# A change to a kernel

A Trainium2 kernel in raw Bass. Each change is traced through the code before it is run; then its result is given, and at the end why.

## The inputs

From the reference program:

~~~python
D_MODEL = 1024
BATCH = 1
SEQ = 512
DEPTH = 1
D_MIX = D_MODEL
N_MIXERS = 4
GROUP_W = D_MIX // N_MIXERS
HEAD_DIM = 64
N_HEADS_G = GROUP_W // HEAD_DIM
SSD_STATE = 128
SSD_CONV = 4
SSD_CHUNK = 128
RWKV_DECAY_LORA = 32
RWKV_A_LORA = 32
RWKV_GATE_LORA = 64
RWKV_GN_EPS = 64e-5
GLA_DK = GROUP_W // 2
GLA_HEAD_K = GLA_DK // N_HEADS_G
GLA_GATE_LORA = 16
GLA_GATE_TAU = 16.0
GLA_CHUNK = 64
MLSTM_CONV = 4
MLSTM_CHUNK = 64
N_EXPERTS = 32
TOP_K = 4
D_EXPERT = D_MODEL
SWIGLU_LIMIT = 7.0
SWIGLU_ALPHA = 1.702
EXPERT_BLOCK = 128
PLE_DIM = 256
DEEPNORM_ALPHA = (2 * DEPTH) ** 0.25
DEEPNORM_BETA = (8 * DEPTH) ** -0.25
LN_EPS = 1e-5
NORM_EPS = 1e-5
SSD_SPLITS = (GROUP_W, GROUP_W, SSD_STATE, SSD_STATE, N_HEADS_G)
RWKV_SPLITS = (GROUP_W, GROUP_W, GROUP_W, RWKV_DECAY_LORA, RWKV_A_LORA, RWKV_GATE_LORA)
GLA_SPLITS = (GLA_DK, GLA_DK, GROUP_W, GLA_GATE_LORA, GROUP_W)
MLSTM_SPLITS = (GROUP_W, GROUP_W, GROUP_W, N_HEADS_G, N_HEADS_G, GROUP_W)
DEPTH_2 = 2
def setup_inputs(seed=0):
    out = dict(first_inputs(seed))
    for name, value in second_inputs(seed + 1).items():
        if name != "x":
            out[name + "_2"] = value
    return out
def setup_inputs(seed=0):
    import zlib
    import numpy as np
    out = dict(_drawn_inputs(seed))
    spreads = {}
    factors = {'mlstm_i_b': 8.0,
     'da_lambda_2': 3.295,
     'da_norm_g_2': 21.443,
     'hg_lb_fwd_2': 8.0,
     'hg_lb_bwd_2': 8.0,
     'hg_norm_g_2': 29.585,
     'conv_b_2': 6.618,
     'mem_2': 3.163,
     'w_mem_kv_2': 3.192}
    for name, (base, spread) in spreads.items():
        noise = np.random.default_rng([zlib.crc32(name.encode()), seed]).standard_normal(out[name].shape)
        drawn = base * np.exp(spread * noise) if base else spread * noise
        out[name] = __import__('jax').numpy.asarray(drawn.astype(out[name].dtype))
    for name, factor in factors.items():
        out[name] = (out[name] * factor).astype(out[name].dtype)
    return out
~~~

## The kernel

This version passes the check below. Parts that the changes do not touch are left out, as marked.

~~~python
from contextlib import ExitStack, contextmanager
import numpy as np
import concourse.bass as bass
from concourse import mybir
F32 = mybir.dt.float32
I32 = mybir.dt.int32
F32R = mybir.dt.float32r
ALU = mybir.AluOpType
ACT = mybir.ActivationFunctionType
AX = mybir.AxisListType
P = 128
S = 512
NT = S // P
D = 1024
# ... lines 15 to 17 left out
FF = 2816
FT = FF // P
# ... lines 20 to 46 left out
def constants():
# ... lines 48 to 59 left out
    quad = (s // 4 == t // 4) & (s <= t)
# ... lines 61 to 138 left out
def stage(nc, *names):
    with ExitStack() as ctx:
        sems = [ctx.enter_context(nc.semaphore(n)) for n in names]
# ... lines 142 to 146 left out
def lasting(nc, *names):
    with ExitStack() as ctx:
        sems = [ctx.enter_context(nc.semaphore(n)) for n in names]
# ... lines 150 to 164 left out
class Kit:
    def __init__(self, nc, const, cols):
        self.nc, self.const, self.cols, self.first, self.mu, self.made = nc, const, cols, None, None, 0
        self.spare, self.last_square, self.ahead = None, None, None
    def sb(self, ctx, name, shape, dtype=F32):
        self.made += 1
        return ctx.enter_context(self.nc.sbuf_tensor(f"{name}_{self.made}", shape, dtype))
# ... lines 172 to 179 left out
    def keep_busy(self, out, *widths):
        for n in widths:
            self.nc.tensor.matmul(out[:, 0:n], self.c("ident"), self.c("fwd", P, 0, n), start=True, stop=True)
# ... lines 183 to 194 left out
def split(K, x, high, low):
    nc = K.nc
    with stage(nc, "high_ready", "low_ready") as (block, high_ready, low_ready):
        @block.scalar
        def _(act):
            for k in range(x.shape[1]):
                nc.scalar.activation(high[:, k, :], x[:, k, :], ACT.Copy).then_inc(high_ready, 1)
        @block.vector
        def _(dve):
            for k in range(x.shape[1]):
                dve.wait_ge(high_ready, k + 1)
                nc.vector.tensor_tensor(low[:, k, :], x[:, k, :], high[:, k, :], ALU.subtract).then_inc(low_ready, 1)
def project(K, w, n_tiles, kt, high, low, n, out, residual=None, alpha=1.0, ring=4):
# ... lines 208 to 210 left out
    with ExitStack() as ctx:
        raw = K.sb(ctx, "w_raw", [P, ring, kt * P])
# ... lines 213 to 215 left out
        with stage(nc, *[f"loaded{r}" for r in range(ring)], "high_ready", "low_ready", "product", "taken") as (block, *sems):
            loaded, (high_ready, low_ready, product, taken) = sems[:ring], sems[ring:]
            @block.sync
            def _(sp):
                for r in range(ring):
                    sp.dma_start(raw[:, r, :], w[r]).then_inc(loaded[r], 16)
                if rounds > 1:
                    with sp.Fori(1, rounds) as i:
                        for r in range(ring):
                            sp.wait_ge(low_ready, (i - 1) * ring + (r + 1))
                            sp.dma_start(raw[:, r, :], w[bass.ds(i * ring + r, 1), :, :].rearrange("a p k -> (a p) k")).then_inc(loaded[r], 16)
            @block.scalar
            def _(act):
                def round_of(i, first):
                    for r in range(ring):
# ... lines 231 to 233 left out
                        nc.scalar.activation(wh[:, r, :], raw[:, r, :], ACT.Copy).then_inc(high_ready, 1)
# ... lines 235 to 239 left out
            def _(dve):
# ... lines 241 to 249 left out
                def round_of(i, first):
                    for r in range(ring):
                        dve.wait_ge(high_ready, i * ring + (r + 1))
                        nc.vector.tensor_tensor(wl[:, r, :], raw[:, r, :], wh[:, r, :], ALU.subtract).then_inc(low_ready, 1)
# ... lines 254 to 263 left out
            def _(pe):
                def round_of(i, first):
                    for r in range(ring):
                        pe.wait_ge(high_ready, i * ring + (r + 1))
# ... lines 268 to 273 left out
                        pe.wait_ge(low_ready, i * ring + (r + 1))
# ... lines 275 to 283 left out
def parts_of(K, x, n=S):
# ... lines 285 to 294 left out
        self.K, self.x, self.m, self.mu, self.var, self.sq = K, x, m, mu, var, sq
# ... lines 296 to 305 left out
        self.K.nc.tensor.matmul(self.mu, weight, total, start=True, stop=True).then_inc(self.shift, 1)
# ... lines 307 to 327 left out
def quarter_sums(K, out, sq, weight=None, stop=False):
# ... lines 329 to 332 left out
class Norm:
    def __init__(self, K, x, gain, bias, mu, spare, sq, root, sems, idle, high=None, low=None):
        self.idle = idle
        self.K, self.x, self.gain, self.bias, self.mu, self.spare, self.sq = K, x, gain, bias, mu, spare, sq
        self.root, self.high, self.low = root, high, low
        (self.mean_ready, self.centred, self.squared, self.var_ready, self.root_ready, self.inverse, self.spread,
         self.scaled, self.biased, self.high_ready, self.low_ready) = sems
# ... lines 340 to 350 left out
    def pe_means(self, pe):
        for j in range(DT):
            mm = self.mean_part(j)
        mm.then_inc(self.mean_ready, 1)
    def pe(self, pe, between=None):
        nc, K = self.K.nc, self.K
        nc.tensor.matmul(self.spare[:, 0:P], K.c("ones"), K.c("zeros"), start=True, stop=False)
        K.keep_busy(self.idle, 384)
        for j in range(DT):
            K.keep_busy(self.idle, 192)
# ... lines 361 to 366 left out
            between()
        K.keep_busy(self.idle, 384, 384)
        self.pe_spread(pe)
# ... lines 370 to 376 stand in the diff
        self.pe_spread(pe)
        self.K.keep_busy(self.idle, 384, 384)
    def pe_quarter_mean(self, pe):
        self.K.keep_busy(self.idle, 512)
        pe.wait_ge(self.mean_ready, 1)
# ... lines 382 to 384 left out
        mm.then_inc(self.mean_ready, 1)
    def act_quarter_mean(self, act):
        self.K.nc.scalar.activation(self.root, self.mu[:, 0:P], ACT.Copy).then_inc(self.mean_ready, 1)
    def pe_spread(self, pe):
        nc, K = self.K.nc, self.K
# ... lines 390 to 404 left out
    def act_results(self, act):
        nc = self.K.nc
        for j in range(DT):
# ... lines 408 to 410 left out
            else:
                nc.scalar.activation(self.high[:, j, :], self.x[:, j, :], ACT.Identity, bias=self.bias(j)).then_inc(self.high_ready, 1)
    def act_bias(self, act, j):
        act.wait_ge(self.low_ready, j + 1)
        self.K.nc.scalar.activation(self.x[:, j, :], self.x[:, j, :], ACT.Identity, bias=self.bias(j)).then_inc(self.biased, 1)
    def dve(self, dve, mean_made):
        nc, K, x = self.K.nc, self.K, self.x
        dve.wait_ge(self.mean_ready, 2 if mean_made else 1)
# ... lines 419 to 424 left out
    def act_early(self, act, offset):
        self.K.nc.scalar.activation(offset, self.mu, ACT.Square).then_inc(self.mean_ready, 1)
        self.act_root(act)
    def dve_early(self, dve):
        nc, x = self.K.nc, self.x
        def centre(j):
            nc.vector.tensor_tensor(x[:, j, :], x[:, j, :], self.mu, ALU.subtract).then_inc(self.centred, 1)
        dve.wait_ge(self.mean_ready, 1)
        centre(0)
        centre(1)
        dve.wait_ge(self.root_ready, 1)
        nc.vector.reciprocal(self.root, self.root).then_inc(self.inverse, 1)
        centre(2)
        centre(3)
        self.dve_results(dve, centre)
    def dve_results(self, dve, centre=None):
        nc, x = self.K.nc, self.x
        dve.wait_ge(self.spread, 1)
        def low_part(j):
            dve.wait_ge(self.high_ready, j + 1)
            nc.vector.scalar_tensor_tensor(self.low[:, j, :], x[:, j, :], self.bias(j), self.high[:, j, :], ALU.add, ALU.subtract).then_inc(self.low_ready, 1)
        for j in range(DT):
            if centre is not None:
                if j in (2, 3, 4, 5):
                    centre(j + 2)
                dve.wait_ge(self.centred, j + 1)
            nc.vector.scalar_tensor_tensor(x[:, j, :], x[:, j, :], self.gain(j), self.spare, ALU.mult, ALU.mult).then_inc(self.scaled, 1)
            if self.high is not None and j >= 2:
                low_part(j - 2)
        if self.high is not None:
            low_part(DT - 2)
            low_part(DT - 1)
def last_norm(K, x, gain, bias, out):
    nc = K.nc
    with ExitStack() as ctx:
        sq = K.sb(ctx, "sq", [P, DT, S])
        root = K.sb(ctx, "root", [P, P])
        idle = K.ps(ctx, "idle", [P, S])
        with stage(nc, *NORM_SEMS, "stored") as (block, *sems):
            norm = Norm(K, x, gain, bias, K.mu[:, :], K.spare[:, :], lambda j: sq[:, j, :], root[:, :], sems[:-1], idle[:, :])
# ... lines 465 to 510 left out
class MemoryTiles:
    def __init__(self, K, a, mem, raw, wh, wl, out):
        self.nc, self.a, self.mem, self.raw, self.wh, self.wl, self.out = K.nc, a, mem, raw, wh, wl, out
        self.high, self.low, self.count = K.mem_parts[:, 0, :, :], K.mem_parts[:, 1, :, :], 2 * MEM_TILES
    def signals(self, sems):
        self.mem_in, self.split_h, self.split_l = sems[0:3]
        self.loaded, (self.w_high, self.w_low, self.product, self.taken), self.stored = sems[3:5], sems[5:9], sems[9:11]
    def sync_mem(self, sp):
        sp.dma_start(self.mem, self.a["mem_2"]).then_inc(self.mem_in, 16)
    def sync_load(self, sp, t):
        if t >= 2:
            sp.wait_ge(self.w_low, t - 1)
        sp.dma_start(self.raw[t % 2][:, :], self.a["w_mem_kv_2"][t // MEM_TILES][t % MEM_TILES]).then_inc(self.loaded[t % 2], 16)
# ... lines 524 to 546 left out
    def scalar_mem(self, act):
        act.wait_ge(self.mem_in, 16)
        self.nc.scalar.activation(self.high, self.mem, ACT.Copy).then_inc(self.split_h, 1)
    def scalar_high(self, act, t):
# ... lines 551 to 553 left out
        self.nc.scalar.activation(self.wh[t % 2][:, :], self.raw[t % 2][:, :], ACT.Copy).then_inc(self.w_high, 1)
# ... lines 555 to 564 left out
    def vector_low(self, dve, t):
# ... lines 566 to 568 left out
        self.nc.vector.tensor_tensor(self.wl[t % 2][:, :], self.raw[t % 2][:, :], self.wh[t % 2][:, :], ALU.subtract).then_inc(self.w_low, 1)
# ... lines 570 to 1151 left out
def opening(K, a, x, y, U, lora, gate_up, g, bonus, e):
# ... lines 1153 to 1161 left out
    with ExitStack() as c1:
        high = K.sb(c1, "x_high", [P, DT, S], F32R)
        low = K.sb(c1, "x_low", [P, DT, S], F32R)
        raw = K.sb(c1, "w_raw", [P, 2, D])
# ... lines 1166 to 1191 left out
        py, pz, pzt = ([G[:, 2 * f + i, :].rearrange("p (g t) -> p g t", t=64) for i in range(2)] for f in range(3))
# ... lines 1193 to 1215 left out
        with stage(nc, *names) as (block, *sems):
# ... lines 1217 to 1224 left out
            def _(sp):
                sp.dma_start(x[:, 0:4, :], a["x"][:, 0:4, :]).then_inc(x_in0, 16)
                sp.dma_start(raw[:, 0, :], a["w_in"][IN_ORDER[0]]).then_inc(loaded[0], 16)
                sp.dma_start(x[:, 4:8, :], a["x"][:, 4:8, :]).then_inc(x_in1, 16)
                sp.dma_start(raw[:, 1, :], a["w_in"][IN_ORDER[1]]).then_inc(loaded[1], 16)
# ... lines 1230 to 1233 left out
                for n in range(2, U_TILES):
# ... lines 1235 to 1237 left out
                    sp.wait_ge(low_ready, n - 1)
                    sp.dma_start(raw[:, n % 2, :], a["w_in"][IN_ORDER[n]]).then_inc(loaded[n % 2], 16)
                sp.wait_ge(const_in, 64)
            @block.tensor
            def _(pe):
                def tile(n, half=None):
                    o = W[:, n % 2, :]
                    ks = range(DT) if half is None else range(4 * half, 4 * half + 4)
                    if not half:
                        pe.wait_ge(high_ready, n + 1)
# ... lines 1248 to 1255 left out
                    if not half:
                        pe.wait_ge(low_ready, n + 1)
# ... lines 1258 to 1447 left out
            def _(act):
# ... lines 1449 to 1452 left out
                def high_part(n):
                    act.wait_ge(loaded[n % 2], 16 * (n // 2) + 16)
                    if n >= 2:
                        act.wait_ge(product, n - 1)
                    nc.scalar.activation(wh[:, n % 2, :], raw[:, n % 2, :], ACT.Copy).then_inc(high_ready, 1)
# ... lines 1458 to 1567 left out
            def _(dve):
# ... lines 1569 to 1572 left out
                def low_part(n):
                    dve.wait_ge(high_ready, n + 1)
                    nc.vector.tensor_tensor(wl[:, n % 2, :], raw[:, n % 2, :], wh[:, n % 2, :], ALU.subtract).then_inc(low_ready, 1)
# ... lines 1576 to 1792 left out
def arrival(K, a, x, y, gates, kept, saved, gain, bias):
    nc = K.nc
    with ExitStack() as ctx:
        high = K.sb(ctx, "y_high", [P, DT, S], F32R)
        low = K.sb(ctx, "y_low", [P, DT, S], F32R)
        raw = K.sb(ctx, "w_raw", [P, 3, D])
# ... lines 1799 to 1829 left out
        with stage(nc, *names, *NORM_SEMS) as (block, *sems):
# ... lines 1831 to 1840 left out
            def _(sp):
                def weights(n):
                    if n >= 3:
                        sp.wait_ge(w_split_l, n - 2)
                    sp.dma_start(raw[:, n % 3, :], a["w_out"][n]).then_inc(loaded[n % 3], 16)
# ... lines 1846 to 1870 left out
            def _(pe):
# ... lines 1872 to 1901 left out
                norm.mean_part(DT - 1).then_inc(norm.mean_ready, 1)
# ... lines 1903 to 1924 left out
            def _(act):
                def high_part(n):
                    act.wait_ge(loaded[n % 3], 16 * (n // 3) + 16)
                    if n >= 2:
                        act.wait_ge(product, n - 1)
                    nc.scalar.activation(wh[:, n % 2, :], raw[:, n % 3, :], ACT.Copy).then_inc(w_split_h, 1)
# ... lines 1931 to 1947 left out
            def _(dve):
                step = Own(dve, own)
                def low_part(n):
# ... lines 1951 to 1954 left out
                    nc.vector.tensor_tensor(wl[:, n % 2, :], raw[:, n % 3, :], wh[:, n % 2, :], ALU.subtract).then_inc(w_split_l, 1)
                for k in range(DT):
                    dve.wait_ge(y_split_h, k + 1)
                    nc.vector.tensor_tensor(low[:, k, :], y[:, k, :], high[:, k, :], ALU.subtract).then_inc(y_split_l, 1)
                    if k == 1:
                        dve.wait_ge(loaded[0], 16)
                        nc.vector.tensor_copy(wh[:, 0, :], raw[:, 0, :]).then_inc(first_split_h, 1)
# ... lines 1962 to 2001 left out
CW = 2048
SLOTS = P
AHEAD = 2
HELD, RAW = 6, 8
# ... lines 2006 to 2008 left out
PAIRS = 6
FEW, WIDE = 2 * PAIRS, EXPERTS - 2 * PAIRS
UNITS = WIDE + PAIRS
# ... lines 2012 to 2031 left out
def mixture(K, a, x, place_y, gates, kept, saved, gain, shift):
# ... lines 2033 to 2035 left out
    with ExitStack() as ctx:
# ... lines 2037 to 2059 left out
        with ExitStack() as held:
# ... lines 2061 to 2079 left out
            raw = K.sb(held, "raw", [P, HELD, CW])
# ... lines 2081 to 2095 left out
        before = y[:, 0, P:2 * P - EXPERTS].rearrange("p (j e) -> p j e", j=NT - 1)
# ... lines 2097 to 2101 left out
        late = sg[:, 0:P].rearrange("p (j e) -> p j e", j=NT)
        with stage(nc, *[f"loaded{r}" for r in range(RAW)], *[f"more_loaded{r}" for r in range(2 * PARTS)], "pair_gates", "first_mask", "first_placed", "first_high", "picked", "rank_made", "ranks_ready", "order_made", "order_ready", "back_made", "back_ready", "late_mixed", "mask_ready", "placed", "few_ready", "number_ready", "g_high", "copied", "gates_turned",
# ... lines 2104 to 2135 left out
            def _(sp):
# ... lines 2137 to 2173 left out
                sp.wait_ge(used, (UNITS - 1) * CHUNKS + 8)
                for n in range(3):
                    ple.sync_gate(sp, n)
                sp.wait_ge(scattered, (UNITS + PAIRS) * 16)
# ... lines 2178 to 2181 left out
            def _(pool):
# ... lines 2183 to 2238 left out
                pool.wait_ge(scattered, (UNITS + PAIRS) * 16)
# ... lines 2240 to 2392 left out
            def _(act):
                def high_part(n, m):
                    piece, arrived, count = slot_of(n, m)
                    act.wait_ge(arrived, count)
                    if m >= PARTS:
                        act.wait_ge(used, n.at * CHUNKS + (m - PARTS + 1))
                    elif n.behind:
                        act.wait_ge(used, n.at * CHUNKS + ((5, 6, 11, 12)[m] - CHUNKS))
                    elif not n.first:
                        act.wait_ge(used, n.at * CHUNKS + (m - PARTS + 1))
                    nc.scalar.activation(wh[:, m % PARTS, :], piece, ACT.Copy).then_inc(w_high, 1)
# ... lines 2404 to 2474 left out
            def _(dve):
# ... lines 2476 to 2611 left out
                nc.vector.tensor_tensor(late, place, room.unsqueeze(1).to_broadcast([P, NT, EXPERTS]), ALU.is_ge).then_inc(late_ready, 1)
                dve.wait_ge(late_ready, 1)
                nc.vector.tensor_tensor(late, late, ranked, ALU.mult).then_inc(late_ready, 1)
# ... lines 2615 to 2637 left out
                dve.wait_ge(used, UNITS * CHUNKS)
# ... lines 2639 to 2641 left out
class RestOfExperts:
    def __init__(self, K, ctx, sems, over, over_ready, x_in, w, bias, late, out, pu, pd):
        self.nc, self.over, self.over_ready, self.x_in, self.w, self.bias, self.late, self.out, self.pd = K.nc, over, over_ready, x_in, w, bias, late, out, pd
        self.pg, self.pv = pu[:, 0:2, :], pu[:, 2:4, :]
        (self.ones_ready, self.x_loaded, self.loaded, self.up, self.clipped, self.sigmoid, self.value, self.glu, self.down, self.added) = sems
# ... lines 2647 to 2661 left out
    def sync(self, sp, used):
        with self.some(sp):
            sp.wait_ge(used, UNITS * CHUNKS)
            sp.dma_start(self.x[:, :, :], self.x_in).then_inc(self.x_loaded, 16)
            with sp.Fori(0, EXPERTS) as e:
                sp.wait_ge(self.added, e * DT + 2)
                sp.dma_start(self.gate[:, :], self.late[bass.ds(e, 1), :].to_broadcast([P, S])).then_inc(self.loaded, 16)
# ... lines 2669 to 2675 left out
    def tensor(self, pe, y_ready):
        nc, wt = self.nc, self.wt
        with self.some(pe):
            pe.wait_ge(y_ready, UNITS * 2)
# ... lines 2680 to 2712 left out
    def vector(self, dve, used):
        nc, gt, vl, value = self.nc, self.gt, self.vl, self.value
        with self.some(dve):
            dve.wait_ge(used, UNITS * CHUNKS)
# ... lines 2717 to 2742 left out
class Embedding:
    def __init__(self, K, ctx, sems, a, x, gain, bias, acc, bank, mu, spare):
        self.K, self.nc, self.a, self.x, self.acc, self.bank = K, K.nc, a, x, acc, bank
# ... lines 2746 to 2762 left out
        self.y_in, self.loaded = sems[:NT], sems[NT:NT + 3]
# ... lines 2764 to 2771 left out
    def sync_gate(self, sp, n):
        if n >= 3:
            sp.wait_ge(self.w_split_l, n - 2)
        sp.dma_start(self.raw[:, n % 3, :], self.a["ple_gate_w"][n]).then_inc(self.loaded[n % 3], 16)
# ... lines 2776 to 2778 left out
    def tensor(self, pe):
        K, nc, x, norm, acc, bank = self.K, self.nc, self.x, self.norm, self.acc, self.bank
# ... lines 2781 to 2828 left out
        norm.mean_part(DT - 1).then_inc(norm.mean_ready, 1)
# ... lines 2830 to 2841 left out
    def scalar(self, act):
        nc, acc, norm = self.nc, self.acc, self.norm
        def high_part(n):
            act.wait_ge(self.loaded[n % 3], 16 * (n // 3) + 16)
            if n >= 2:
                act.wait_ge(self.product, n - 1)
            nc.scalar.activation(self.wh[:, n % 2, :], self.raw[:, n % 3, :], ACT.Copy).then_inc(self.w_split_h, 1)
# ... lines 2849 to 2871 left out
    def vector(self, dve):
        nc, x, high, low, g = self.nc, self.x, self.high, self.low, self.g
        def low_part(n):
            dve.wait_ge(self.w_split_h, n + 1)
            nc.vector.tensor_tensor(self.wl[:, n % 2, :], self.raw[:, n % 3, :], self.wh[:, n % 2, :], ALU.subtract).then_inc(self.w_split_l, 1)
# ... lines 2877 to 2898 left out
def first_block(K, a, x, outer):
    nc = K.nc
    with ExitStack() as ctx:
# ... lines 2902 to 2904 left out
        with ExitStack() as c2:
# ... lines 2906 to 2913 left out
            U = K.sb(c2, "U", [P, U_TILES, S])
            K.first = K.sb(c2, "first", [P, FIRST_W])
            gate_up = K.sb(c2, "gate_up", [P, P])
            lora = K.sb(c2, "lora", [P, 256])
            g = K.sb(c2, "g", [P, 2, S])
            bonus = K.sb(c2, "bonus", [P, 2, S])
            e = K.sb(c2, "gla_decay", [P, 2, S])
# ... lines 2921 to 2925 left out
            arrival(K, a, x, y, gates, kept, saved, lambda t: K.col("ln1_g", t), lambda t: K.col("ln1_b", t))
            K.mu = K.ps(outer, "x_mu", [P, S])
            mixture(K, a, x, y, gates, kept, saved, lambda t: K.col("ln2_g", t), lambda t: K.col("ln2_b", t))
# ... lines 2929 to 2934 stand in the diff
QUADS = ["hff", "hfb", "hq", "sums", "z0", "z1", "z2", "att", "vt", "hout", "dq", "dk", "dv"]
TILE_AT = [16, 17, 18, 19, 12, 13, 14, 15, 24, 25, 26, 27, 20, 21, 22, 23] + list(range(12)) + [32, 33, 34, 28, 29, 30, 31, 35]
NTILE = 36
T_FF, T_Q, T_I, T_FB, T_DQ, T_DK, T_DV, T_MX, T_G = 0, 4, 8, 12, 16, 20, 24, 28, 31
OUT_UNITS = [(t, f) for f in (0, 1) for t in range(4)] + [(t, f) for t in range(4, 8) for f in (0, 1)]
def mixers(K, a, layer, x, cs, sn, gain, bias):
    nc = K.nc
    lam_init = 0.8 - 0.6 * float(np.exp(-0.3 * layer))
    share = 1.0 - lam_init
    with ExitStack() as ctx:
        with ExitStack() as c0:
            high = K.sb(c0, "x_high", [P, DT, S], F32R)
            low = K.sb(c0, "x_low", [P, DT, S], F32R)
            raw = K.sb(c0, "w_raw", [P, 3, D])
            wh = K.sb(c0, "w_high", [P, FIRST_TILES, D], F32R)
            wl = K.sb(c0, "w_low", [P, 2, D], F32R)
        with ExitStack() as c1:
# ... lines 2952 to 2956 left out
            quad = {}
            late = {}
            for name in QUADS:
                with ExitStack() as c2:
                    if name == "dq":
                        late["da_parts"] = K.sb(c2, "da_parts", [P, 2, H, S], F32R)
                    if name == "sums":
# ... lines 2964 to 2969 stand in the diff
            ends = K.sb(c1, "ends", [P, H, NT])
            lb = K.sb(c1, "lb", [P, 3, 2, H])
            eps = K.sb(c1, "eps", [P, 2])
# ... lines 2973 to 2983 left out
            kk = [quad["hff"], quad["hfb"]]
            q, b, att, vt, hout = quad["hq"], quad["sums"], quad["att"], quad["vt"], quad["hout"]
            z = [quad["z0"], quad["z1"], quad["z2"]]
            dq, dk, dv = quad["dq"], quad["dk"], quad["dv"]
            dvt, hgate, mx, dout = quad["hff"], quad["hfb"], quad["hq"], quad["sums"]
            prob, mem_kv, mout = quad["z0"], quad["vt"], quad["z1"]
            hsq, hsd, dsq = quad["z1"], quad["z2"][:, 0, :], quad["z2"][:, 0:2, :]
            dsd = quad["z2"][:, 2, :].rearrange("p (h t) -> p h t", t=P)
            xsq = [quad["z0"], quad["z1"]]
            dparts = late["da_parts"]
# ... lines 2994 to 3001 stand in the diff
            mvt = attt[:, 1024:2048].rearrange("p (t c) -> p t c", t=2)
            kv_k = mem_kv[:, 0:2, :].rearrange("p a (h m) -> p (a h) m", m=MEM)
            kv_v = mem_kv[:, 2:4, :].rearrange("p a (h m) -> p (a h) m", m=MEM)
# ... lines 3005 to 3018 left out
            def unit_width(n):
                return D if n < NTILE else 6 * P
            def raw_of(n):
                return ahead[n][0] if n < given else raw[:, n % 3, 0:unit_width(n)]
            def high_of(n):
                return ahead[n][1] if n < given else wh[:, n % 3, 0:unit_width(n)]
# ... lines 3025 to 3037 left out
            names = ["loaded0", "loaded1", "loaded2", "mem_in", "high_ready", "low_ready", "product", "taken", "lam_prod", "lam_sum",
# ... lines 3039 to 3046 left out
            with stage(nc, *names) as (block, *sems):
                (loaded0, loaded1, loaded2, mem_in, high_ready, low_ready, product, taken, lam_prod, lam_sum,
# ... lines 3049 to 3059 left out
                x_low = norm.low_ready
# ... lines 3061 to 3064 left out
                def _(sp):
                    if given:
                        sp.dma_start(raw[:, 0, :], a["w_in_2"][layer][TILE_AT[3]]).then_inc(loaded[0], 16)
                        sp.dma_start(raw[:, 1, :], a["w_in_2"][layer][TILE_AT[4]]).then_inc(loaded[1], 16)
                        sp.dma_start(raw[:, 2, :], a["w_in_2"][layer][TILE_AT[5]]).then_inc(loaded[2], 16)
                    for n in range(2 * given, NTILE + len(OUT_UNITS)):
                        if n >= 3:
                            sp.wait_ge(low_ready, n - 2)
                        if n >= NTILE:
                            t, f = OUT_UNITS[n - NTILE]
                            src = a["w_out_2"][layer][t][:, f * 6 * P:(f + 1) * 6 * P]
                        else:
                            src = a["w_in_2"][layer][TILE_AT[n]]
                        sp.dma_start(raw[:, n % 3, 0:unit_width(n)], src).then_inc(loaded[n % 3], 16)
                        if n == 1 and layer == 0:
                            sp.dma_start(pos[:, :], a["positions_2"].to_broadcast([P, S])).then_inc(positions_in, 16)
# ... lines 3081 to 3090 stand in the diff
                        pool.wait_ge(low_ready, given)
                    nc.gpsimd.memset(att[:, :, :], 0.0).then_inc(cleared, 1)
                    pool.wait_ge(chunk_done, 4)
                    nc.gpsimd.memset(att[:, :, :], 0.0).then_inc(cleared, 1)
                @block.tensor
                def _(pe):
                    def room_for(n):
                        if n >= 31:
                            pe.wait_ge(taken, n)
                        elif n >= 2:
                            pe.wait_ge(taken, n - 1)
                    def tile(n, half=None):
                        o = bank_of(n)
                        ks = range(DT) if half is None else range(4 * half, 4 * half + 4)
                        if not half:
                            pe.wait_ge(high_ready, n + 1 - given)
# ... lines 3107 to 3111 left out
                        if not half:
                            pe.wait_ge(low_ready, n + 1)
# ... lines 3114 to 3118 left out
                    def first_tiles():
                        for k in range(DT):
                            c = slice(k * P, (k + 1) * P)
                            pe.wait_ge(norm.high_ready, k + 1)
                            for n in range(FIRST_TILES):
                                if k == 0 and n >= given:
                                    pe.wait_ge(high_ready, n + 1)
# ... lines 3126 to 3129 left out
                        for n in range(FIRST_TILES):
                            pe.wait_ge(low_ready, n + 1)
# ... lines 3132 to 3285 left out
                    def turn_mem(t):
# ... lines 3287 to 3289 left out
                        else:
                            pe.wait_ge(mem_in, 16)
# ... lines 3292 to 3297 left out
                    def d_means(heads):
                        pe.wait_ge(d_squared, heads[-1] + 1)
                        if heads[0] == 0:
                            pe.wait_ge(taken, NTILE)
# ... lines 3302 to 3313 left out
                    def out_unit(i, between=None):
# ... lines 3315 to 3317 left out
                        pe.wait_ge(high_ready, n + 1 - given)
# ... lines 3319 to 3335 left out
                        pe.wait_ge(low_ready, n + 1)
# ... lines 3337 to 3340 left out
                    def mem_scores(n):
                        h, j = steps[n]
                        if j == 0:
                            pe.wait_ge(taken, (30, 30, 31, NTILE)[h])
                        if n == 0:
                            pe.wait_ge(mem_in, 16)
# ... lines 3347 to 3465 left out
                    for i in range(4, len(OUT_UNITS)):
                        if i == len(OUT_UNITS) - 3:
                            early.pe_shift(pe, dv[:, 0, :])
                        out_unit(i, squares if i == len(OUT_UNITS) - 1 else None)
                    early.pe_offset(pe, 7)
                @block.scalar
                def _(act):
                    def high_part(n):
                        act.wait_ge(loaded[n % 3], 16 * ((n - given) // 3) + 16)
                        if n >= 3:
                            act.wait_ge(product, n - 2)
# ... lines 3477 to 3483 stand in the diff
                        func = ACT.Sigmoid if n < T_Q else ACT.Copy
                        scale = 0.125 if T_DQ <= n < T_DK else P ** -0.5 if T_MX <= n < T_G or n == NTILE - 1 else 1.0
                        nc.scalar.activation(destination[n], bank_of(n), func, scale=scale).then_inc(taken, 1)
                    def after(n):
                        take(n)
                        high_part(n + 3)
# ... lines 3490 to 3699 left out
                    high_part(NTILE + 3)
# ... lines 3701 to 3705 left out
                    high_part(NTILE + 4)
                    act.wait_ge(d_normed, H)
                    y_high(dout[:, 3, :], 11)
                    for i in range(5, len(OUT_UNITS)):
                        high_part(NTILE + i)
                    early.act_warm(act)
                    for j in (0, 1):
                        early.act_square(act, j)
                    next_part(0)
                    next_part(1)
# ... lines 3716 to 3721 stand in the diff
                def _(dve):
                    step = Own(dve, own)
                    def low_part(n):
                        if n >= given:
                            dve.wait_ge(high_ready, n + 1 - given)
                        if n >= 2:
                            dve.wait_ge(product, n - 1)
                        nc.vector.tensor_tensor(wl[:, n % 2, 0:unit_width(n)], raw_of(n), high_of(n), ALU.subtract).then_inc(low_ready, 1)
# ... lines 3730 to 3744 left out
                    def clamp(d):
# ... lines 3746 to 3751 left out
                        if layer:
# ... lines 3753 to 3875 left out
                    def h_norm(h):
                        dve.wait_ge(h_spread, h + 1)
                        nc.vector.scalar_tensor_tensor(hout[:, h, :], hout[:, h, :], K.col("hg_norm_g_2", layer), L[:, h, :], ALU.mult, ALU.mult).then_inc(h_normed, 1)
# ... lines 3879 to 3886 left out
                    def d_norm(h):
                        dve.wait_ge(d_spread, h + 1)
                        spread = acc[:, 0, :] if h < 3 else X1[:, :]
                        nc.vector.scalar_tensor_tensor(dout[:, h, :], dout[:, h, :], K.col("da_norm_g_2", layer), spread, ALU.mult, ALU.mult).then_inc(d_normed, 1)
# ... lines 3891 to 3893 left out
                    def out_take(t):
                        dve.wait_ge(product, NTILE + OUT_UNITS.index((t, 1)) + 1)
# ... lines 3896 to 4075 left out
                    for t in (6, 7):
                        dve.wait_ge(product, NTILE + OUT_UNITS.index((t, 1)) + 1)
                        early.dve_take(dve, t, L[:, t % 4, :])
            K.last_square = kk[1][:, 3, :]
            K.ahead = list(zip(next_raw, next_high))
def feed_forward(K, a, layer, x, gain, bias):
    nc = K.nc
    w_up, w_down = a["w_up_2"][layer], a["w_down_2"][layer]
    wcol, bcol = COLS["conv_w_2"][0] + 3 * 2 * FT * layer, COLS["conv_b_2"][0] + 2 * FT * layer
    PART = FT // 2
    UP = 2 * FT
    UNITS = UP + 2 * DT
    with ExitStack() as ctx:
# ... lines 4089 to 4092 left out
        hh = K.sb(ctx, "h_high", [P, FT, S], F32R)
        hl = K.sb(ctx, "h_low", [P, FT, S], F32R)
        raw = K.sb(ctx, "w_raw", [P, 3, PART * P])
        whs = K.sb(ctx, "w_high", [P, 2 * D + PART * P], F32R)
        wl = K.sb(ctx, "w_low", [P, 2, PART * P], F32R)
        with ExitStack() as c1:
            next_cv = K.sb(c1, "ahead", [P, 2, D], F32R)
# ... lines 4100 to 4104 left out
        with stage(nc, "loaded0", "loaded1", "loaded2", "high_ready", "low_ready", "product", "centre", "sides", "silu", "full", "done",
                   "done_low", "taken", *EARLY_SEMS, *NORM_SEMS) as (block, *sems):
            loaded = sems[:3]
            high_ready, low_ready, product, centre, sides, silu, full, done, done_low, taken = sems[3:13]
            norm = Norm(K, x, gain, bias, K.mu[:, :], K.spare[:, :], None, cv[:, 0, 0:P], sems[13 + len(EARLY_SEMS):], ps[:, 0, 0, :], high, low)
            early = Early(K, x, 7, K.mu[:, :], K.spare[:, :], lambda j: sq[:, j, :], sems[13:13 + len(EARLY_SEMS)])
            ahead = K.ahead
            next_high = [next_cv[:, 0, :], next_cv[:, 1, :], whs[:, PART * P:PART * P + D]]
            following = FIRST_TILES if layer == 0 else 0
# ... lines 4114 to 4129 stand in the diff
                    elif u < UP:
                        src = w_up[u // 2][:, u % 2 * DT * P:(u % 2 + 1) * DT * P]
                    else:
                        t, f = (u - UP) // 2, u % 2
                        src = w_down[t][:, f * PART * P:(f + 1) * PART * P]
                    sp.dma_start(raw[:, u % 3, 0:width(u)], src).then_inc(loaded[u % 3], 16)
            @block.tensor
            def _(pe):
                def up_low(u):
                    o = ps[:, u // 2 % 2, u % 2, :]
                    pe.wait_ge(low_ready, u + 1)
                    for k in range(DT):
                        c = slice(k * P, (k + 1) * P)
                        mm = nc.tensor.matmul(o, wl[:, u % 2, c], high[:, k, :], start=False, stop=(k == DT - 1))
                    mm.then_inc(product, 1)
                def first_up():
# ... lines 4146 to 4163 stand in the diff
                        nc.tensor.matmul(o, wh(u)[:, c], low[:, k, :], start=False, stop=False)
                    up_low(u)
                def down(t, f, between=None):
                    u, o = UP + 2 * t + f, acc[:, t % 2, :]
                    if t >= 2 and f == 0:
# ... lines 4169 to 4175 stand in the diff
                        nc.tensor.matmul(o, wh(u)[:, c], hl[:, f * PART + k, :], start=False, stop=False)
                    if between is not None:
                        between()
                    pe.wait_ge(low_ready, u + 1)
# ... lines 4180 to 4185 left out
                def squares():
                    early.pe_start(pe)
                    for j in range(DT - 1):
# ... lines 4189 to 4195 stand in the diff
                    down(t, 1, squares if t == DT - 1 else None)
                early.pe_offset(pe, DT - 1)
# ... lines 4198 to 4212 stand in the diff
                def middle(n, g):
                    act.wait_ge(product, 2 * n + g + 1)
                    o = n + FT * g
                    nc.scalar.activation(cv[:, g, :], ps[:, n % 2, g, :], ACT.Identity, bias=K.cols[:, bcol + o:bcol + o + 1],
                                         scale=K.cols[:, wcol + 2 * FT + o:wcol + 2 * FT + o + 1]).then_inc(centre, 1)
# ... lines 4218 to 4227 stand in the diff
                    act.wait_ge(sides, n * 4 + 4)
                    nc.scalar.activation(sg[:, :], cv[:, 0, :], ACT.Silu).then_inc(silu, 1)
                    act.wait_ge(full, n + 1)
                    nc.scalar.activation(hh[:, n, :], sg[:, :], ACT.Copy).then_inc(done, 1)
                for u in range(UP + 2, UNITS):
                    high_part(u)
                early.act_warm(act)
                for i in range(following - 1):
                    next_part(i)
                for j in range(DT - 1):
                    early.act_square(act, j)
                if following:
                    next_part(2)
                early.act_square(act, DT - 1)
# ... lines 4242 to 4249 stand in the diff
                def left(n, g):
                    dve.wait_ge(centre, 2 * n + g + 1)
                    o = wcol + n + FT * g
                    nc.vector.scalar_tensor_tensor(cv[:, g, 1:S], ps[:, n % 2, g, 0:S - 1], K.cols[:, o:o + 1], cv[:, g, 1:S],
                                                   ALU.mult, ALU.add).then_inc(sides, 1)
                def right(n, g):
                    dve.wait_ge(sides, 4 * n + 2 * g + 1)
                    o = wcol + 4 * FT + n + FT * g
                    nc.vector.scalar_tensor_tensor(cv[:, g, 0:S - 1], ps[:, n % 2, g, 1:S], K.cols[:, o:o + 1], cv[:, g, 0:S - 1],
                                                   ALU.mult, ALU.add).then_inc(sides, 1)
                def take(t):
                    dve.wait_ge(product, UP + 2 * t + 2)
# ... lines 4262 to 4266 left out
                for n in range(FT):
# ... lines 4268 to 4280 left out
                for t in range(DT):
                    if t:
                        low_part(UP + 2 * t)
                        take(t - 1)
                        low_part(UP + 2 * t + 1)
# ... lines 4286 to 4289 left out
                dve.wait_ge(product, UNITS)
                early.dve_take(dve, DT - 1, acc[:, (DT - 1) % 2, :])
        K.last_square = sq[:, DT - 1, :]
        K.ahead = [(raw[:, i, 0:D], next_high[i]) for i in range(FIRST_TILES)]
# ... lines 4294 to 4297 left out
        K.spare = K.ps(ctx, "x_var", [P, S])
        for layer in range(2):
# ... lines 4300 to 4346 left out
        K = Kit(nc, const, cols)
        K.mem_parts = mem_parts
# ... lines 4349 to 4361 left out
~~~

## The check

Each version is built for the chip and then run in the instruction-level simulator with its race detector on. The run must end, and the outputs must be finite and agree with the reference within bounds. A version can fail by a data race, a semaphore race, a deadlock, NaN or inf, wrong values, a read of memory that it has not written, or a refusal by the build. The simulator fills memory that was never written with NaN and refuses most reads of bytes that still belong to an earlier tile.

## Change 1, to the kernel above

~~~diff
--- before.py
+++ after.py
@@ -370,7 +370,7 @@
         K.keep_busy(self.idle, 384, 384)
     def pe_early(self, pe, last, offset):
         quarter_sums(self.K, self.spare, last)
-        self.K.keep_busy(self.idle, 512)
+        self.K.keep_busy(self.idle, 192)
         pe.wait_ge(self.mean_ready, 1)
         quarter_sums(self.K, self.spare, offset, self.K.c("minus128", P, 0, 1).to_broadcast([P, 32]), True).then_inc(self.var_ready, 1)
         self.K.keep_busy(self.idle, 384, 384)
@@ -2929,6 +2929,7 @@
         c1.close()
 MIX_TILES = 12
 FIRST_TILES = 3
+FIRST_UNITS = 4
 TWO_PI_HI = 6.28125
 TWO_PI_LO = float(2 * np.pi - 6.28125)
 ROUND = 1.5 * 2.0 ** 23
@@ -2964,6 +2965,8 @@
                         late["ahead_0"] = K.sb(c2, "ahead", [P, 2, D], F32R)
                     if name == "z0":
                         late["ahead_1"] = K.sb(c2, "ahead", [P, 2, D], F32R)
+                    if name == "z2":
+                        late["ahead_2"] = K.sb(c2, "ahead", [P, D], F32R)
                     if name == "dv":
                         late["positions"] = K.sb(c2, "positions", [P, S], I32)
                 quad[name] = K.sb(c1, name, [P, H, S])
@@ -2994,8 +2997,8 @@
             ahead, given = K.ahead, 0 if K.ahead is None else FIRST_TILES
             queries = quad["hq"][:, :, :].rearrange("p h s -> p (h s)")
             totals = quad["sums"][:, :, :].rearrange("p h s -> p (h s)")
-            next_raw = [queries[:, 0:D], queries[:, D:2 * D], totals[:, 0:D]]
-            next_high = [late["ahead_0"][:, 1, :], late["ahead_1"][:, 0, :], late["ahead_1"][:, 1, :]]
+            next_raw = [queries[:, 0:D], queries[:, D:2 * D], totals[:, 0:D], quad["z1"][:, 2:4, :].rearrange("p h s -> p (h s)")]
+            next_high = [late["ahead_0"][:, 1, :], late["ahead_1"][:, 0, :], late["ahead_1"][:, 1, :], late["ahead_2"][:, :]]
             pos, angle, turns = late["positions"], dk[:, 0, :], dk[:, 1, :]
             attt = att[:, :, :].rearrange("p h s -> p (h s)")
             pT = attt[:, 0:1024].rearrange("p (a t q) -> p a t q", a=2, q=P)
@@ -3081,10 +3084,10 @@
                         if n == T_MX + 3:
                             sp.wait_ge(chunk_done, 8)
                             sp.dma_start(mem_kv[:, :, :].rearrange("p h (a m) -> p (h a) m", m=MEM), a["mem_kv"][layer]).then_inc(mem_in, 16)
-                    for u in range(FIRST_TILES):
+                    for u in range(FIRST_UNITS):
                         n = NTILE + len(OUT_UNITS) + u
-                        sp.wait_ge(low_ready, n - 2)
-                        sp.dma_start(next_raw[u], a["w_up_2"][layer][u // 2][:, u % 2 * D:(u % 2 + 1) * D]).then_inc(loaded[n % 3], 16)
+                        sp.wait_ge(low_ready, min(n - 2, NTILE + len(OUT_UNITS)))
+                        sp.dma_start(next_raw[u], a["w_up_2"][layer][u // 2][:, u % 2 * D:(u % 2 + 1) * D]).then_inc(mem_in if u == 3 else loaded[n % 3], 16)
                 @block.gpsimd
                 def _(pool):
                     if given:
@@ -3477,7 +3480,10 @@
                         nc.scalar.activation(high_of(n), raw_of(n), ACT.Copy).then_inc(high_ready, 1)
                     def next_part(u):
                         n = NTILE + len(OUT_UNITS) + u
-                        act.wait_ge(loaded[n % 3], 16 * ((n - given) // 3) + 16)
+                        if u == 3:
+                            act.wait_ge(mem_in, 32)
+                        else:
+                            act.wait_ge(loaded[n % 3], 16 * ((n - given) // 3) + 16)
                         nc.scalar.activation(next_high[u], next_raw[u], ACT.Copy)
                     def take(n):
                         act.wait_ge(product, n + 1)
@@ -3716,6 +3722,7 @@
                     for j in range(2, 6):
                         early.act_square(act, j)
                     next_part(2)
+                    next_part(3)
                     for j in (6, 7):
                         early.act_square(act, j)
                 @block.vector
@@ -4114,16 +4121,18 @@
             def width(u):
                 return DT * P if u < UP or u >= UNITS else PART * P
             def raw_of(u):
-                return ahead[u][0] if u < FIRST_TILES else raw[:, u % 3, 0:width(u)]
+                return ahead[u][0] if u < FIRST_UNITS else raw[:, u % 3, 0:width(u)]
             def wh(u):
-                if u < FIRST_TILES:
+                if u < FIRST_UNITS:
                     return ahead[u][1]
                 at = u % 3 * D if u < UP else (2 * D, 0)[u % 2]
                 return whs[:, at:at + width(u)]
+            def landed(u):
+                return 16 * (u // 3 - (1 if u % 3 == 0 else 0))
             @block.sync
             def _(sp):
-                for u in range(FIRST_TILES, UNITS + following):
-                    if u >= 6:
+                for u in range(FIRST_UNITS, UNITS + following):
+                    if u >= FIRST_UNITS + 3:
                         sp.wait_ge(low_ready, u - 2)
                     if u >= UNITS:
                         src = a["w_in_2"][layer + 1][TILE_AT[u - UNITS]]
@@ -4146,18 +4155,18 @@
                     for k in range(DT):
                         c = slice(k * P, (k + 1) * P)
                         pe.wait_ge(norm.high_ready, k + 1)
-                        for u in range(FIRST_TILES):
+                        for u in range(FIRST_UNITS):
                             nc.tensor.matmul(ps[:, u // 2 % 2, u % 2, :], wh(u)[:, c], high[:, k, :], start=(k == 0), stop=False)
                         pe.wait_ge(norm.low_ready, k + 1)
-                        for u in range(FIRST_TILES):
+                        for u in range(FIRST_UNITS):
                             nc.tensor.matmul(ps[:, u // 2 % 2, u % 2, :], wh(u)[:, c], low[:, k, :], start=False, stop=False)
-                    for u in range(FIRST_TILES):
+                    for u in range(FIRST_UNITS):
                         up_low(u)
                 def up(n, g):
                     u, o = 2 * n + g, ps[:, n % 2, g, :]
                     if n >= 2 and g == 0:
                         pe.wait_ge(sides, 4 * (n - 1))
-                    pe.wait_ge(high_ready, u + 1 - FIRST_TILES)
+                    pe.wait_ge(high_ready, u + 1 - FIRST_UNITS)
                     for k in range(DT):
                         c = slice(k * P, (k + 1) * P)
                         nc.tensor.matmul(o, wh(u)[:, c], high[:, k, :], start=(k == 0), stop=False)
@@ -4169,7 +4178,7 @@
                         pe.wait_ge(taken, t - 1)
                     if t == 0:
                         pe.wait_ge(done_low, (f + 1) * PART)
-                    pe.wait_ge(high_ready, u + 1 - FIRST_TILES)
+                    pe.wait_ge(high_ready, u + 1 - FIRST_UNITS)
                     for k in range(PART):
                         c = slice(k * P, (k + 1) * P)
                         nc.tensor.matmul(o, wh(u)[:, c], hh[:, f * PART + k, :], start=(f == 0 and k == 0), stop=False)
@@ -4189,7 +4198,7 @@
                         early.pe_square(pe, j)
                 norm.pe_early(pe, K.last_square, sg[:, :])
                 first_up()
-                for u in range(FIRST_TILES, UP):
+                for u in range(FIRST_UNITS, UP):
                     up(u // 2, u % 2)
                 for t in range(DT):
                     down(t, 0, shift if t == DT - 1 else None)
@@ -4198,15 +4207,15 @@
             @block.scalar
             def _(act):
                 def high_part(u):
-                    act.wait_ge(loaded[u % 3], 16 * (u // 3))
+                    act.wait_ge(loaded[u % 3], landed(u))
                     if u > UP:
                         act.wait_ge(product, u - 1)
-                    else:
+                    elif u >= FIRST_UNITS + 3:
                         act.wait_ge(product, u - 2)
                     nc.scalar.activation(wh(u), raw_of(u), ACT.Copy).then_inc(high_ready, 1)
                 def next_part(i):
                     u = UNITS + i
-                    act.wait_ge(loaded[u % 3], 16 * (u // 3))
+                    act.wait_ge(loaded[u % 3], landed(u))
                     if i == 2:
                         act.wait_ge(product, UNITS - 1)
                     nc.scalar.activation(next_high[i], raw[:, u % 3, 0:D], ACT.Copy)
@@ -4218,10 +4227,12 @@
                 norm.act_early(act, sg[:, :])
                 norm.act_results(act)
                 for n in range(FT):
-                    if n < FT - 1:
+                    if n == 0:
+                        high_part(FIRST_UNITS)
+                    elif 1 < n < FT - 1:
                         high_part(2 * n + 3)
                     middle(n, 0)
-                    high_part(2 * n + 4 if n < FT - 1 else UP + 1)
+                    high_part(FIRST_UNITS + 1 if n == 0 else 2 * n + 4 if n < FT - 1 else UP + 1)
                     middle(n, 1)
                     if n < DT:
                         norm.act_bias(act, n)
@@ -4242,8 +4253,8 @@
             @block.vector
             def _(dve):
                 def low_part(u):
-                    if u >= FIRST_TILES:
-                        dve.wait_ge(high_ready, u + 1 - FIRST_TILES)
+                    if u >= FIRST_UNITS:
+                        dve.wait_ge(high_ready, u + 1 - FIRST_UNITS)
                     if u >= 2:
                         dve.wait_ge(product, u - 1)
                     nc.vector.tensor_tensor(wl[:, u % 2, 0:width(u)], raw_of(u), wh(u), ALU.subtract).then_inc(low_ready, 1)
~~~

### Trace

1. Hunks in order.
   - `pe_early`: one `keep_busy` width goes from 512 to 192.
   - `FIRST_UNITS = 4` is added.
   - `late["ahead_2"]`, [P, D] F32R, is made just before quad `z2`.
   - `next_raw` and `next_high` get a fourth entry (`z1[:, 2:4, :]`, `ahead_2`).
   - The mixers' sync loop runs four units. Its wait is capped with `min`, and unit 3 signals `mem_in`.
   - `next_part(3)` waits `mem_in` at 32 and is called after `next_part(2)`.
   - `feed_forward`: `raw_of`, `wh`, the new `landed`, the sync loop, `first_up`, `up`, `down`, `high_part`, `next_part`, the ACT order and `low_part` move from 3 to 4.

2. `keep_busy(self.idle, 192)` writes idle[:, 0:192] with start and stop set. In `feed_forward` idle is `ps[:, 0, 0, :]`. `first_up` later opens that bank on the same queue with start=(k == 0). TensorE matmuls complete in program order, so the shorter filler alters timing only.

3. Does `ahead_2` cost space or collide? It is 1024 x 4 = 4096 bytes, made inside `c2`. `c2` closes before `quad["z2"]` (4 x 512 x 4 = 8192 bytes) is made, so it aliases z2[:, 0:2, :] and adds no height. The z1 view is 2 x 512 = 1024 elements, equal to D. The source is `w_up_2[layer][1][:, 1024:2048]`. Shapes match, and an ACT copy into F32R is the form the other entries use.

4. Mixers' DMA waits. n = 52, 53, 54, 55 gives waits of 50, 51, 52 and min(53, 52) = 52. `low_ready` ends at 36 + 16 = 52, so the fourth wait can be met; an uncapped 53 could not.

5. Does `mem_in` become ambiguous? The printed first increment is the `mem_kv` load, giving 16, with waits at 16 in `turn_mem` and `mem_scores`. The second DMA is issued at `low_ready` 52. `low_part(51)` first waits `product` 50, so PE has finished output units that follow memory attention. The waits at 16 were therefore met by the first load alone. The wait at 32 needs both loads complete. No mixing is found.

6. Who still uses z1[:, 2:4] when the DMA lands? Its names are `z[1]`, `hsq`, `mout` and `xsq[1]`. `hsq` and `mout` feed the mixed tiles. Product 50 covers out units 0 to 13, both halves f of tiles 0 to 4, so every mixed tile had its parts made. If the early squares lived in `xsq`, squares 6 and 7 would collide. However, `K.last_square = kk[1][:, 3, :]` puts the last square in `hfb`, and `next_part(1)` already writes z0 right after squares 0 and 1. The `Early` lambda itself is left out; the printed lines point to `kk`.

7. Who still uses z2[:, 0:2] when `next_part(3)` writes it? `dsq` and `hsd` live there. ACT passed `act.wait_ge(d_normed, H)` before the last y part. `d_norm` follows `d_spread`, which follows the means read from the squares. The old readers are finished.

8. Do the fourth pair's bytes survive into `feed_forward`? Exact bases are left out. Take quads at B + 8i KiB: z1[2:4] is B+44..48 and z2[0:2] is B+48..52, with `att` starting at B+56. The pool waits `low_ready` at `given` before clearing `att`, which fits feed_forward's `raw` lying over `att` and `vt`. With x parts of 32 KiB and hh and hl of 44 each, `raw` starts at 120; B = 68 puts `att` at 124. Then the new pair is at 112..120, inside `hl` tiles 18 to 21. Those are written at n = 18 and later, long after unit 3's product. `raw` (120 up) and `whs` (136.5 up) are clear of it. The hidden allocations leave some doubt.

9. Feed-forward loads. Units start at 4: 4 in slot 1, 5 in slot 2, 6 in slot 0, none with a former tenant in this stage. Unit 7 (slot 1) waits `low_ready` 5, meaning unit 4's low part is done. `landed`: 4 gives 16, 5 gives 16, 6 gives 16(2-1)=16, 7 gives 32, 9 gives 32. Last: u = 60 in slot 0 gives 16 x 19 = 304, and slot 0 holds units 6, 9, ..., 60, nineteen loads. u = 61 gives 320 for units 4..61, twenty loads. The counts agree.

10. `high_part` order on ACT. n=0: 4, 5. n=1: 6. n=2: 7, 8. n=20: 43, 44. n=21: 45. Then 46 onward. Each unit occurs once, ascending, as `high_ready >= u + 1 - 4` requires. `whs` slots: 4 in 1, 5 in 2, 6 in 0, all unused; 7 reuses slot 1 and waits `product` 5, meaning unit 4 is done. Dropping the product wait for 4 to 6 frees nothing still read.

11. Does any cycle arise? At n=2 ACT waits `product` 5, unit 4. PE's `up(2, 0)` waits `sides` 4, made by DVE from `middle(0, 0)` and `middle(0, 1)`, already issued, and `high_ready` 1. `low_part(4)` needs `high_ready` 1 and `product` 3, the latter given by `first_up`. The DVE loop is partly left out, but every unit's high part is issued no later than in the old order. No cycle shows.

12. PSUM in `first_up`: units 0..3 take banks (0,0), (0,1), (1,0), (1,1), one group each with its own start at k=0, so no `first_mm` clears another's bits. `low_part(2)` waits `product` 1 and `low_part(3)` waits 2, protecting `wl` slots 0 and 1. `up_low(3)` waits `low_ready` 4. `middle(1, 1)` waits `product` 4. `range(4, 44)` begins at `up(2, 0)`, so nothing is done twice.

13. Lists: `zip(next_raw, next_high)` gives four pairs for `ahead[0..3]`. `feed_forward` still hands three to the next mixers, whose `given` is `FIRST_TILES`. Both uses index in range.

14. Weighing: no certain fault is found. The riskiest new access is the DMA into z1[:, 2:4], closed by `low_ready` 52 behind `product` 50; what remains is the unseen layout and square placement. The forecast is a pass.

Verdict before the run: it passes the check (chance of passing: 84 in 100).

### Result

The version passed the check. It also gave the right result on a Trainium2 chip.

## Why change 1 passed

A near version failed with a semaphore race:

~~~text
SemaphoreRace: SP (I-9835) increments semaphore 101:loaded1 from 288 to 304 and is not ordered after Activation (I-13291)'s wait for it >= 288, which can be met by SP (I-9829) (incremented it to 288) and also by this update: on hardware the wait may pass after either.
~~~

From that version to this one:

~~~diff
--- before.py
+++ after.py
@@ -430,10 +430,11 @@
         def centre(j):
             nc.vector.tensor_tensor(x[:, j, :], x[:, j, :], self.mu, ALU.subtract).then_inc(self.centred, 1)
-        for j in range(3):
-            centre(j)
+        dve.wait_ge(self.mean_ready, 1)
+        centre(0)
+        centre(1)
         dve.wait_ge(self.root_ready, 1)
         nc.vector.reciprocal(self.root, self.root).then_inc(self.inverse, 1)
+        centre(2)
         centre(3)
-        centre(4)
         self.dve_results(dve, centre)
     def dve_results(self, dve, centre=None):
@@ -445,5 +446,5 @@
         for j in range(DT):
             if centre is not None:
-                if j in (3, 4, 5):
+                if j in (2, 3, 4, 5):
                     centre(j + 2)
                 dve.wait_ge(self.centred, j + 1)
@@ -3087,5 +3088,5 @@
                         n = NTILE + len(OUT_UNITS) + u
                         sp.wait_ge(low_ready, min(n - 2, NTILE + len(OUT_UNITS)))
-                        sp.dma_start(next_raw[u], a["w_up_2"][layer][u // 2][:, u % 2 * D:(u % 2 + 1) * D]).then_inc(loaded[n % 3], 16)
+                        sp.dma_start(next_raw[u], a["w_up_2"][layer][u // 2][:, u % 2 * D:(u % 2 + 1) * D]).then_inc(mem_in if u == 3 else loaded[n % 3], 16)
                 @block.gpsimd
                 def _(pool):
@@ -3480,5 +3481,8 @@
                     def next_part(u):
                         n = NTILE + len(OUT_UNITS) + u
-                        act.wait_ge(loaded[n % 3], 16 * ((n - given) // 3) + 16)
+                        if u == 3:
+                            act.wait_ge(mem_in, 32)
+                        else:
+                            act.wait_ge(loaded[n % 3], 16 * ((n - given) // 3) + 16)
                         nc.scalar.activation(next_high[u], next_raw[u], ACT.Copy)
                     def take(n):
~~~

The fourth preload breaks most easily on its completion semaphore. Unit u has n = 52 + u, so u = 0 and u = 3 both map to `loaded[1]`. In layer 0 the ACT wait for u = 0 is 16·(52 // 3) + 16 = 288. The near version sent unit 3's increment there as well, from 288 to 304. The `min` cap lets SP issue unit 3 at `low_ready` 52. `next_part` increments nothing and SP does not wait for unit 0's load, so that issue is ordered neither after ACT's wait nor after the increment it counts. This is the pair the message names, and its rule decides the case: the wait may pass after either update. The Trainium skill's DMA page gives the hardware reason: early engine completions of a second DMA can fill the first one's count, so ACT could copy `next_raw[0]` before it has landed (that effect: not run).

The passing line is `.then_inc(mem_in if u == 3 else loaded[n % 3], 16)`, paired with `act.wait_ge(mem_in, 32)`. Reusing `mem_in` is ordered. `low_part(51)` waits for `product` 50, which follows the PE waits for 16, and SP issues unit 3 only after `low_ready` 52. In the kernel before the change, three preload units used three different semaphores. Earlier ring loads are ordered by `low_ready`, which follows ACT's wait through `high_ready`.

The trace in hindsight. The forecast was right. Step 5 decided it: it orders both uses of `mem_in`, though it never asks what unit 3 would do to the 288 wait on `loaded[1]`, the hazard the near version exposed. Step 6 is false in "both halves f of tiles 0 to 4": out units 0 to 13 end at (6, 1), so they cover tiles 0 to 6; its conclusion stands. Step 6's place for the early squares and step 8's addresses rested on left-out lines. The result settles that no reported fault comes from either, not the exact layout. Step 11's DVE order was partly unseen; the run ended without deadlock.

To carry over. When a prefetch ring gains one unit more than it has semaphores and its issue wait is capped, check that the added DMA is ordered after the wait on the earlier unit that shares its semaphore, or after the increments that this wait counts.
